# A change to a kernel

A Trainium2 kernel in Tile. Each change is traced through the code before it is run; then its result is given, and at the end why.

## The inputs

From the reference program:

~~~python
D_MODEL = 1024
BATCH = 1
SEQ = 512
DEPTH = 2
HEAD_DIM = 64
BLOCK = 128
LRU_WIDTH = D_MODEL // 2
LRU_BLOCKS = 8
LRU_BLOCK = LRU_WIDTH // LRU_BLOCKS
CONV_WIDTH = 4
LRU_C = 8.0
FOX_HEADS = (D_MODEL // 2) // HEAD_DIM
DIL_HEADS = (D_MODEL // 2) // HEAD_DIM
DIL_PATTERN = ((128, 1), (512, 4), (2048, 16))
SWA_Q_HEADS = (D_MODEL // 2) // HEAD_DIM
SWA_KV_HEADS = 2
SWA_WINDOW = 128
MEM_LEN = 256
XA_HEADS = 4
XA_HEAD_DIM = D_MODEL // XA_HEADS
D_FF = 4 * D_MODEL
ROPE_THETA = 10000.0
EPS = 1e-6
N_EVEN = (DEPTH + 1) // 2
N_ODD = DEPTH // 2
FOX_W = FOX_HEADS * HEAD_DIM
DIL_W = DIL_HEADS * HEAD_DIM
SWA_QW = SWA_Q_HEADS * HEAD_DIM
SWA_KW = SWA_KV_HEADS * HEAD_DIM
AB_IN = 2 * LRU_WIDTH + 3 * FOX_W + FOX_HEADS
AB_MIX = LRU_WIDTH + FOX_W
CD_IN = 3 * DIL_W + SWA_QW + 2 * SWA_KW
CD_MIX = DIL_W + SWA_QW
kernel_name = "hybrid_rglru_fox_dilated_swa_trunk"
_drawn_inputs = setup_inputs
def setup_inputs(seed: int = 0) -> dict:
    key = jax.random.key(seed)
    ks = iter(jax.random.split(key, 40))
    f32 = jnp.float32
    def nrm(shape, scale):
        return scale * jax.random.normal(next(ks), shape, f32)
    def gain(shape):
        return 1.0 + 0.05 * jax.random.normal(next(ks), shape, f32)
    a8 = jax.random.uniform(next(ks), (N_EVEN, LRU_WIDTH), f32, 0.9, 0.999)
    a0 = a8 ** (1.0 / LRU_C)
    lru_lambda = jnp.log(a0) - jnp.log1p(-a0)
    return {
        "x": nrm((BATCH, SEQ, D_MODEL), 1.0),
        "mem": nrm((BATCH, MEM_LEN, D_MODEL), 1.0),
        "ab_norm": gain((N_EVEN, D_MODEL)),
        "ab_w_in": nrm((N_EVEN, D_MODEL, AB_IN), D_MODEL ** -0.5),
        "ab_conv_w": nrm((N_EVEN, CONV_WIDTH, LRU_WIDTH), CONV_WIDTH ** -0.5),
        "ab_conv_b": nrm((N_EVEN, LRU_WIDTH), 0.05),
        "lru_w_a": nrm((N_EVEN, LRU_BLOCKS, LRU_BLOCK, LRU_BLOCK), LRU_BLOCK ** -0.5),
        "lru_b_a": nrm((N_EVEN, LRU_WIDTH), 0.05),
        "lru_w_i": nrm((N_EVEN, LRU_BLOCKS, LRU_BLOCK, LRU_BLOCK), LRU_BLOCK ** -0.5),
        "lru_b_i": nrm((N_EVEN, LRU_WIDTH), 0.05),
        "lru_lambda": lru_lambda,
        "fox_b_f": jax.random.uniform(next(ks), (N_EVEN, FOX_HEADS), f32, 1.0, 4.0),
        "ab_w_out": nrm((N_EVEN, AB_MIX, D_MODEL), AB_MIX ** -0.5),
        "cd_norm": gain((N_ODD, D_MODEL)),
        "cd_w_in": nrm((N_ODD, D_MODEL, CD_IN), D_MODEL ** -0.5),
        "cd_sink": nrm((N_ODD, SWA_Q_HEADS), 0.5),
        "cd_w_out": nrm((N_ODD, CD_MIX, D_MODEL), CD_MIX ** -0.5),
        "xa_norm": gain((DEPTH, D_MODEL)),
        "xa_mem_norm": gain((DEPTH, D_MODEL)),
        "xa_w_q": nrm((DEPTH, D_MODEL, D_MODEL), D_MODEL ** -0.5),
        "xa_w_kv": nrm((DEPTH, D_MODEL, 2 * D_MODEL), D_MODEL ** -0.5),
        "xa_w_o": nrm((DEPTH, D_MODEL, D_MODEL), D_MODEL ** -0.5),
        "mlp_norm": gain((DEPTH, D_MODEL)),
        "mlp_w_up": nrm((DEPTH, D_MODEL, D_FF), D_MODEL ** -0.5),
        "mlp_w_down": nrm((DEPTH, D_FF, D_MODEL), D_FF ** -0.5),
        "final_norm": gain((D_MODEL,)),
    }
def setup_inputs(seed=0):
    import zlib
    import numpy as np
    out = dict(_drawn_inputs(seed))
    spreads = {}
    factors = {'lru_b_a': 8.0,
     'lru_b_i': 8.0,
     'cd_norm': 4.137,
     'cd_sink': 37.099,
     'xa_norm': 8.0,
     'xa_mem_norm': 5.948}
    for name, (base, spread) in spreads.items():
        noise = np.random.default_rng([zlib.crc32(name.encode()), seed]).standard_normal(out[name].shape)
        drawn = base * np.exp(spread * noise) if base else spread * noise
        out[name] = __import__('jax').numpy.asarray(drawn.astype(out[name].dtype))
    for name, factor in factors.items():
        out[name] = (out[name] * factor).astype(out[name].dtype)
    return out
~~~

## The kernel

This version passes the check below. Parts that the changes do not touch are left out, as marked.

~~~python
import math
from contextlib import ExitStack
import numpy as np
import concourse.bass as bass
import concourse.tile as tile
from concourse import mybir
F32 = mybir.dt.float32
F32R = mybir.dt.float32r
BF16 = mybir.dt.bfloat16
AF = mybir.ActivationFunctionType
ALU = mybir.AluOpType
AX = mybir.AxisListType
PSUM = bass.MemoryType.PSUM
S = 512
D = 1024
MEM = 256
EPS = 1e-6
NEG = -1e30
_COLS = {}
_N = 0
for _name, _w in [
    ("ab_norm", 8), ("cd_norm", 8), ("xa_norm", 16), ("xa_mem_norm", 16), ("mlp_norm", 16),
# ... lines 23 to 27 left out
NPAR = _N
def build(ctx, tc, a):
    nc = tc.nc
    V, A, G, T, SY = nc.vector, nc.scalar, nc.gpsimd, nc.tensor, nc.sync
    cst = ctx.enter_context(tc.tile_pool(name="cst", bufs=1))
    big = ctx.enter_context(tc.tile_pool(name="big", bufs=1))
    wp = ctx.enter_context(tc.tile_pool(name="wp", bufs=3))
    wk = ctx.enter_context(tc.tile_pool(name="wk", bufs=1))
    sm = ctx.enter_context(tc.tile_pool(name="sm", bufs=4))
    psm = ctx.enter_context(tc.tile_pool(name="psm", bufs=4, space=PSUM))
    pss = ctx.enter_context(tc.tile_pool(name="pss", bufs=2, space=PSUM))
    pst = ctx.enter_context(tc.tile_pool(name="pst", bufs=1, space=PSUM))
    BUFS = {"hgh": 8, "hgl": 8, "acth": 8, "actl": 8, "qkh": 4, "qkl": 4, "vh": 4, "vl": 4,
            "kv": 8, "pth": 4, "ptl": 4}
    cnt = [0]
    def t2k(tag, dt=F32, shape=None):
        cnt[0] += 1
        return wk.tile(shape or [128, 512], dt, tag=tag, name=f"{tag}_{cnt[0]}", bufs=BUFS[tag])
    def pmm():
        cnt[0] += 1
        return psm.tile([128, 512], F32, tag="mm", name=f"mm_{cnt[0]}", bufs=3)
    def psc():
        cnt[0] += 1
        return pss.tile([128, 512], F32, tag="s", name=f"s_{cnt[0]}", bufs=2)
    def ptr():
        cnt[0] += 1
        return pst.tile([128, 512], F32, tag="t", name=f"t_{cnt[0]}", bufs=2)
    def ppv():
        cnt[0] += 1
        return pst.tile([128, 512], F32, tag="pv", name=f"pv_{cnt[0]}", bufs=1)
    def small(w, tag="sm", bufs=6, dt=F32):
        cnt[0] += 1
        return sm.tile([128, w], dt, tag=f"{tag}{w}", name=f"{tag}_{cnt[0]}", bufs=bufs)
    par = cst.tile([128, NPAR], F32, name="par")
    SY.dma_start(out=par, in_=a["par"])
    def col(name, i):
        c = _COLS[name] + i
        return par[:, c:c + 1]
    hT = big.tile([128, 8, S], F32, name="hT")
    started = []
    first = wp.tile([128, 1024], F32, tag="wr", name="wr_first", bufs=2)
# ... lines 69 to 73 left out
    ident = cst.tile([128, 128], F32, name="ident")
    SY.dma_start(out=ident, in_=a["ident"])
    ones = cst.tile([128, 2], F32R, name="ones")
# ... lines 77 to 79 left out
    ready, now = {}, [0.0]
    def step(c, f, need=(), give=()):
        return (c, f, need, give)
    def emit(s):
        c, f, need, give = s
        now[0] = max([now[0], *(ready[x] for x in need)])
        f()
        now[0] += c
        for x, late in give:
            ready[x] = now[0] + late
    def run(steps):
        for s in steps:
            emit(s)
    def merge(*lists):
        tot = [max(sum(s[0] for s in x), 1e-9) for x in lists]
        at = [0] * len(lists)
        done = [0.0] * len(lists)
        while True:
            left = [i for i in range(len(lists)) if at[i] < len(lists[i])]
            if not left:
                return
            when = {i: max([0.0, *(ready.get(x, 1e9) for x in lists[i][at[i]][2])]) for i in left}
            can = [i for i in left if when[i] <= now[0]]
            if can:
                i = min(can, key=lambda i: (done[i] + 0.5 * lists[i][at[i]][0]) / tot[i])
            else:
                i = min(left, key=lambda i: when[i])
                assert when[i] < 1e8, lists[i][at[i]][2]
            s = lists[i][at[i]]
            at[i] += 1
            done[i] += s[0]
            emit(s)
    def hi_lo(hi, lo, src, scale=None):
        if scale is None:
            A.activation(out=hi, in_=src, func=AF.Copy)
            V.tensor_tensor(out=lo, in0=src, in1=hi.bitcast(F32), op=ALU.subtract)
        else:
            A.activation(out=hi, in_=src, func=AF.Copy, scale=scale)
            V.scalar_tensor_tensor(out=lo, in0=src, scalar=scale, in1=hi.bitcast(F32),
                                   op0=ALU.mult, op1=ALU.subtract)
    def chunk(src):
        cnt[0] += 1
        i = cnt[0]
        started.append(i)
        with tc.high_priority(100 if len(started) > 4 else 0):
            raw = wp.tile([128, 1024], F32, tag="wr", name=f"wr_{i}", bufs=2)
            h = wp.tile([128, 1024], F32R, tag="wh", name=f"wh_{i}", bufs=3)
            lo = wp.tile([128, 1024], F32R, tag="wl", name=f"wl_{i}", bufs=3)
            SY.dma_start(out=raw, in_=src)
            hi_lo(h, lo, raw)
        return h, lo
    def mm3(ps, wh, wl, xh, xl, start, stop):
        T.matmul(ps, lhsT=wh, rhs=xh, start=start, stop=False)
        T.matmul(ps, lhsT=wh, rhs=xl, start=False, stop=False)
        T.matmul(ps, lhsT=wl, rhs=xh, start=False, stop=stop)
    def proj(src, xs, after, n=S, ks=range(8), need=(), give=(), bank=None):
        st = {}
        def f(k):
            def g():
                if not st:
                    st["ps"] = (bank or pmm)()[:, :n]
                    st["w"] = [c.rearrange("p (k m) -> p k m", k=8) for c in (src if type(src) is tuple else chunk(src))]
                h, lo = st["w"]
                mm3(st["ps"], h[:, k, :], lo[:, k, :], xs[k][0], xs[k][1], k == ks[0], k == ks[-1])
                if k == ks[-1]:
                    after(st["ps"])
            return g
        return [step(0.65 * n / S, f(k), need[k] if len(need) == 8 else need if k == ks[0] else (), give if k == ks[-1] else ()) for k in ks]
    def proj2(src, xs, k0, afters, need=()):
        st = {}
        def f(e, k):
            def g():
                if "w" not in st:
                    st["w"] = [c.rearrange("p (e k m) -> p e k m", e=2, k=4) for c in chunk(src)]
                if k == 0:
                    st["ps"] = pmm()
                h, lo = st["w"]
                x = xs[k0 + k]
                mm3(st["ps"], h[:, e, k, :], lo[:, e, k, :], x[0], x[1], k == 0, k == 3)
                if k == 3:
                    afters[e](st["ps"])
            return g
        return [step(0.65, f(e, k), need[k] if need else ()) for e in range(2) for k in range(4)]
    def proj_v(srcs, xs, rstd, out, nb=4, tags=("vh", "vl"), give=()):
        st = {}
        def f(kk, k2):
            def g():
                if not st:
                    st["ps"] = [pmm() for _ in range(min(nb, 3))] + [psc() for _ in range(nb - 3)]
                if k2 == 0:
                    st["w"] = [c.rearrange("p (k m) -> p k m", k=2) for c in chunk(srcs[kk])]
                h, lo = st["w"]
                k = 2 * kk + k2
                for b in range(nb):
                    c = slice(b * 128, (b + 1) * 128)
                    xh, xl = xs[k][0][:, c], xs[k][1][:, c]
                    T.matmul(st["ps"][b], lhsT=xh, rhs=h[:, k2, :], start=k == 0, stop=False)
                    T.matmul(st["ps"][b], lhsT=xh, rhs=lo[:, k2, :], start=False, stop=False)
                    T.matmul(st["ps"][b], lhsT=xl, rhs=h[:, k2, :], start=False, stop=k == 7)
                if k == 7:
                    for b in range(nb):
                        o = (t2k(tags[0], F32R), t2k(tags[1], F32R))
                        hi_lo(o[0], o[1], st["ps"][b], scale=None if rstd is None else rstd()[:, b:b + 1])
                        out.append(o)
            return g
        return [step(0.65 * nb, f(kk, k2), (), give if (kk, k2) == (3, 1) else ()) for kk in range(4) for k2 in range(2)]
    def split_h(e, gname, gi):
        h, lo = t2k("hgh", F32R), t2k("hgl", F32R)
        hi_lo(h, lo, hT[:, e, :], scale=col(gname, gi))
        return h, lo
    class Stats:
        def __init__(self, nb=4):
            cnt[0] += 1
            self.nb, self.n, self.i = nb, nb * 128, cnt[0]
            self.ssq = wk.tile([128, S], F32, tag="ssq", name=f"ssq_{self.i}", bufs=1)[:, :self.n]
        def square(self, out, src, eng):
            if eng is A:
                A.activation(out=out, in_=src, func=AF.Square)
            else:
                eng.tensor_tensor(out=out, in0=src, in1=src, op=ALU.mult)
        def add(self, e, src, sq=A, eng=G):
            n = self.n
            if e == 0:
                self.square(self.ssq, src, sq)
            elif e < 7:
                q = wk.tile([128, S], F32, tag="sq", name=f"sq_{self.i}_{e}", bufs=2)[:, :n]
                self.square(q, src, sq)
                eng.tensor_tensor(out=self.ssq, in0=self.ssq, in1=q, op=ALU.add)
                if e == 6:
                    self.a = (t2k("kv", F32R)[:, :n], t2k("kv", F32R)[:, :n])
                    hi_lo(self.a[0], self.a[1], self.ssq)
            else:
                self.b = (t2k("kv", F32R)[:, :n], t2k("kv", F32R)[:, :n])
                A.activation(out=self.b[0], in_=src, func=AF.Square)
                q = wk.tile([128, S], F32, tag="sq", name=f"sq_{self.i}_{e}", bufs=2)[:, :n]
                V.tensor_tensor(out=q, in0=src, in1=src, op=ALU.mult)
                V.tensor_tensor(out=self.b[1], in0=q, in1=self.b[0].bitcast(F32), op=ALU.subtract)
        def rstd(self):
            nb = self.nb
            ps = ptr()
            parts = (*self.a, *self.b)
            for b in range(nb):
                for i, x in enumerate(parts):
                    T.matmul(ps[:, 2 * b:2 * b + 2], lhsT=x[:, b * 128:(b + 1) * 128], rhs=ones,
                             start=i == 0, stop=i == 3)
            ms = small(4)
            V.tensor_scalar(out=ms[:, :nb], in0=ps[:, :2 * nb].rearrange("p (b t) -> p b t", t=2)[:, :, 0],
                            scalar1=1.0 / D, scalar2=EPS, op0=ALU.mult, op1=ALU.add)
            self.r = small(4, tag="rstd")
            G.tensor_tensor(out=self.r[:, :nb], in0=ms[:, :nb], in1=half_neg[:, :nb], op=ALU.pow)
            return self.r
    half_neg = cst.tile([128, 4], F32, name="half_neg")
    G.memset(half_neg, -0.5)
    def spread(r, nb=4):
        ps = ptr()
        for b in range(nb):
            T.matmul(ps[:, b * 128:(b + 1) * 128], lhsT=r[:, b:b + 1].to_broadcast([128, 128]),
                     rhs=ident, start=True, stop=True)
        return ps
    Rt = cst.tile([128, S], F32, name="Rt")
# ... lines 240 to 253 left out
    def abs_of(out, z, w, tag):
        V.tensor_scalar(out=out, in0=z, scalar1=-1.0, scalar2=None, op0=ALU.mult)
        V.tensor_tensor(out=out, in0=out, in1=z, op=ALU.max)
    def soft(p, i, ps, bias, dens, sink=None):
# ... lines 258 to 269 left out
    def to_pt(blocks, n):
        ps = ptr()
        for src, c in blocks:
            T.transpose(ps[:, c:c + 128], src, ident)
        h, lo = t2k("pth", F32R), t2k("ptl", F32R)
        hi_lo(h[:, :n], lo[:, :n], ps[:, :n])
        return h, lo
    def evac_half(y, r0, ps):
        A.activation(out=y[0][r0:r0 + 64, :], in_=ps[r0:r0 + 64, :], func=AF.Copy)
        V.tensor_tensor(out=y[1][r0:r0 + 64, :], in0=ps[r0:r0 + 64, :],
                        in1=y[0][r0:r0 + 64, :].bitcast(F32), op=ALU.subtract)
    class Head:
        def __init__(self, name, hh, qk, vs, vcol, bias, y, mask_diag=None, window=False, sink=None, need_s=(),
                     need_v=(), give_s=(), give_y=()):
            self.name, self.need_s, self.need_v, self.give_s, self.give_y = name, need_s, need_v, give_s, give_y
            self.hh, self.qk, self.vs, self.vcol, self.bias, self.y = hh, qk, vs, vcol, bias, y
            self.mask, self.window, self.sink = mask_diag, window, sink
            self.k0 = [max(0, i - 1) if window else 0 for i in range(4)]
            self.w = [128 * (i + 1 - self.k0[i]) for i in range(4)]
            self.off = [sum(self.w[:i]) for i in range(4)]
        def score(self, i):
            if i == 3:
                cnt[0] += 1
                self.P = wk.tile([128, 1280], F32, tag="p", name=f"p_{cnt[0]}", bufs=2)
# ... lines 294 to 304 left out
        def tr(self, j):
            if j == 3:
                self.pt = {}
            iq = range(j, min(4, j + 2) if self.window else 4)
            bl = []
            for i in iq:
                c = self.off[i] + (j - self.k0[i]) * 128
                bl.append((self.P[:, c:c + 128], (i - j) * 128))
            self.pt[j] = (*to_pt(bl, 128 * len(bl)), 128 * len(bl))
        def pv(self, j):
            if j == 3:
                self.po = ppv()
            h, lo, n = self.pt[j]
            v, c = self.vs()[j], self.vcol
            vh, vl = v[0][:, c:c + 128], v[1][:, c:c + 128]
            o = self.po[:, j * 128:j * 128 + n]
            kw = {"skip_group_check": True}
            T.matmul(o, lhsT=vh, rhs=h[:, :n], start=(j == 3), stop=False, **kw)
            T.matmul(o, lhsT=vh, rhs=lo[:, :n], start=False, stop=False, **kw)
            T.matmul(o, lhsT=vl, rhs=h[:, :n], start=False, stop=(j == 0), **kw)
            if j == 0:
                evac_half(self.y(), 64 * self.hh, self.po)
        def steps(self, prev):
            c = 3 / 2400.0
            s = [step(self.w[i] * c, lambda i=i: self.score(i), self.need_s if i == 3 else (),
                      [(("P", self.name, i), 4.0), *(self.give_s if i == 0 else ())]) for i in (3, 2, 1, 0)]
            if prev is None:
                return s
            t, p = prev.out_steps()
            return [t[0], s[0], t[1], p[0], s[1], t[2], p[1], s[2], t[3], p[2], s[3], p[3]]
        def out_steps(self):
            c = 3 / 2400.0
            iq = [range(j, min(4, j + 2) if self.window else 4) for j in range(4)]
            t = [step(len(iq[j]) * 0.11, lambda j=j: self.tr(j), [("P", self.name, i) for i in iq[j]],
                      [(("T", self.name, j), 2.0)]) for j in (3, 2, 1, 0)]
            p = [step(len(iq[j]) * 128 * c, lambda j=j: self.pv(j), [("T", self.name, j), *self.need_v],
                      self.give_y if j == 0 else ()) for j in (3, 2, 1, 0)]
            return t, p
        def tail(self):
            t, p = self.out_steps()
            return [t[0], t[1], p[0], t[2], p[1], t[3], p[2], p[3]]
    def add_h(e, ps):
        V.tensor_tensor(out=hT[:, e, :], in0=hT[:, e, :], in1=ps, op=ALU.add)
    def new_h(e, gname, gi, hg, st):
        if gname is not None:
            hg.append(split_h(e, gname, gi + e))
        st.add(e, hT[:, e, :])
    def out_half(src, ys, half, then=None, need=()):
        def after(e):
            def f(ps):
                add_h(e, ps)
                if then is not None:
                    then(e)
            return f
        return [proj2(src[half * 4 + e2], ys, 4 * half, (after(2 * e2), after(2 * e2 + 1)), need)
                for e2 in range(4)]
    def mixer0():
        st = Stats()
        hg = []
        w0 = tuple(wp.tile([128, 1024], F32R, tag=t, name=f"{t}_first", bufs=3) for t in ("wh", "wl"))
        for e in range(8):
            hg.append(split_h(e, "ab_norm", e))
            if e in (0, 2):
                c = slice(e * 256, e * 256 + 512)
                hi_lo(w0[0][:, c], w0[1][:, c], first[:, c])
            if e == 5:
                w1 = chunk(a["ab_w_in"][1])
        sp4 = cst.tile([128, 4], F32, name="sp4")
        sp8 = cst.tile([128, 4], F32, name="sp8")
        def softplus():
            lam = par[:, _COLS["lam"]:_COLS["lam"] + 4]
            al = small(4, tag="lru")
            abs_of(al, lam, 4, "lru")
            el = small(4, tag="lru")
            A.activation(out=el, in_=al, func=AF.Exp, scale=-1.0)
            sp = small(4, tag="lru")
            log1p_of(sp, el, 4, "lru")
# ... lines 382 to 385 left out
            V.tensor_scalar(out=sp8, in0=sp, scalar1=-8.0, scalar2=None, op0=ALU.mult)
        psu, us, gates, rs_, is_, gs, ys = {}, {}, {}, {}, {}, {}, []
        gw = []
        def conv(b):
            u = t2k("kv")
            V.tensor_tensor(out=u, in0=psu.pop(b), in1=Rt, op=ALU.mult)
            uc = t2k("kv")
            A.activation(out=uc, in_=u, func=AF.Identity, scale=col("conv_w", 12 + b), bias=col("conv_b", b))
            for sft in (1, 2, 3):
                V.scalar_tensor_tensor(out=uc[:, sft:], in0=u[:, :S - sft], scalar=col("conv_w", (3 - sft) * 4 + b),
                                       in1=uc[:, sft:], op0=ALU.mult, op1=ALU.add)
            uh, ul = t2k("pth", F32R), t2k("ptl", F32R)
            hi_lo(uh, ul, uc)
            us[b] = (uc, uh, ul)
        def gate(b):
            uc, uh, ul = us.pop(b)
            if not gw:
                gw.extend(c.rearrange("p (g m) -> p g m", g=8) for c in chunk(a["lru_w"]))
            pa = pmm()
            mm3(pa, gw[0][:, b, :], gw[1][:, b, :], uh, ul, True, True)
            r, ii = t2k("acth"), t2k("actl")
            A.activation(out=r, in_=pa, func=AF.Sigmoid, bias=col("b_a", b))
            pi = pmm()
            mm3(pi, gw[0][:, 4 + b, :], gw[1][:, 4 + b, :], uh, ul, True, True)
            A.activation(out=ii, in_=pi, func=AF.Sigmoid, bias=col("b_i", b))
            V.tensor_tensor(out=ii, in0=ii, in1=uc, op=ALU.mult)
            rs_[b], is_[b] = r, ii
        def gelu_in(b, ps):
            g = t2k("qkh" if b < 2 else "qkl")
            V.tensor_tensor(out=g, in0=ps, in1=Rt, op=ALU.mult)
            gs[b] = g
        def recur():
# ... lines 418 to 420 left out
            for b in range(4):
                th, r = t2k("kv"), rs_[b]
                A.activation(out=th, in_=r, func=AF.Tanh, scale=sp4[:, b:b + 1])
                A.activation(out=r, in_=r, func=AF.Exp, scale=sp8[:, b:b + 1])
                V.scalar_tensor_tensor(out=th, in0=r, scalar=1.0, in1=th, op0=ALU.add, op1=ALU.mult)
                V.tensor_scalar(out=r, in0=th, scalar1=-1.0, scalar2=1.0, op0=ALU.mult, op1=ALU.add)
                V.scalar_tensor_tensor(out=th, in0=r, scalar=1.0, in1=th, op0=ALU.add, op1=ALU.mult)
                mv.append(th)
            for b in range(4):
                A.activation(out=mv[b], in_=mv[b], func=AF.Sqrt)
            for b in range(4):
# ... lines 432 to 435 left out
                hi_lo(y[0], y[1], mv[b])
                ys.append(y)
        def stash(b):
            def f(ps):
                psu[b] = ps
            return f
        def u_proj(b, bank=None):
            return proj(a["ab_w_in"][b], hg, stash(b), bank=bank)
        fx = {}
        def f_proj():
            fw = cst.tile([128, 8, 16], F32R, name="fw")
            hi_lo(fw[:, :, 0:8], fw[:, :, 8:16], fraw)
            ps = pmm()
            for k in range(8):
                T.matmul(ps[:16, :], lhsT=fw[:, k, :], rhs=hg[k][0], start=(k == 0), stop=False)
                T.matmul(ps[:16, :], lhsT=fw[:, k, :], rhs=hg[k][1], start=False, stop=(k == 7))
            fx["t"] = t2k("kv")
            A.activation(out=fx["t"][:16, :], in_=ps[:16, :], func=AF.Copy)
        def f_log():
            ps = ptr()
            for b in range(4):
                T.transpose(ps[:, b * 16:(b + 1) * 16], fx["t"][:16, b * 128:(b + 1) * 128], ident[:16, :16])
            f2 = small(64, tag="f2", bufs=1)
            A.activation(out=f2, in_=ps[:, :64], func=AF.Copy)
            z = small(32, tag="f", bufs=6)
            f3 = f2.rearrange("p (b t h) -> p b t h", b=4, t=2)
            z3 = z.rearrange("p (b h) -> p b h", b=4)
            V.tensor_tensor(out=z3, in0=f3[:, :, 0, :], in1=f3[:, :, 1, :], op=ALU.add)
            V.tensor_tensor(out=z3, in0=z3, in1=st.r.rearrange("p (b o) -> p b o", o=1).to_broadcast([128, 4, 8]),
                            op=ALU.mult)
            bf = par[:, _COLS["b_f"]:_COLS["b_f"] + 8].rearrange("p (o h) -> p o h", o=1).to_broadcast([128, 4, 8])
            V.tensor_tensor(out=z3, in0=z3, in1=bf, op=ALU.add)
            az = small(32, tag="f", bufs=6)
            abs_of(az, z, 32, "f")
            A.activation(out=az, in_=az, func=AF.Exp, scale=-1.0)
            lf = small(32, tag="f", bufs=6)
            log1p_of(lf, az, 32, "f")
            V.scalar_tensor_tensor(out=lf, in0=z, scalar=0.0, in1=lf, op0=ALU.min, op1=ALU.subtract)
            fx["lf"] = tuple(small(32, tag=f"lf{i}", bufs=1, dt=F32R) for i in range(2))
            hi_lo(*fx["lf"], lf)
        ch = cst.tile([40, S], F32R, tag="chdm", name="ch")
        G.memset(ch.bitcast(F32), 0.0)
        self_ = cst.tile([40, 8], F32, name="self")
        sel = cst.tile([40, 8], F32R, name="sel")
        identb = cst.tile([128, 128], BF16, name="identb")
        cmask = cst.tile([128, 128], BF16, name="cmask")
        fraw = t2k("kv")[:, :64].rearrange("p (k m) -> p k m", k=8)
        def consts():
            trif, tri_ = (wk.tile([128, 1280], t, tag="p", name=f"tri_{t}", bufs=2) for t in (F32, F32R))
            SY.dma_start(out=trif[:, :S], in_=a["tri"])
            V.tensor_copy(tri_[:, :S], trif[:, :S])
            fx["tri"] = tri_
            SY.dma_start(out=fraw, in_=a["f_w"])
            SY.dma_start(out=self_, in_=a["sel"])
            V.tensor_copy(sel, self_)
            V.tensor_copy(identb, ident)
            cmf = t2k("kv")[:, :128]
            SY.dma_start(out=cmf, in_=a["cmask"])
            V.tensor_copy(cmask, cmf)
        def f_sum():
            ps = pmm()
            for b in range(4):
                for i, part in enumerate(fx["lf"]):
                    T.matmul(ps[:8, b * 128:], lhsT=part[:, b * 8:(b + 1) * 8], rhs=fx["tri"][:, :S - b * 128],
                             start=(b == 0 and i == 0), stop=(b == 3 and i == 1))
            A.activation(out=ch[0:8, :], in_=ps[:8, :], func=AF.Copy, scale=-8.0)
            V.scalar_tensor_tensor(out=ch[32:40, :], in0=ps[:8, :], scalar=-8.0, in1=ch[0:8, :].bitcast(F32),
                                   op0=ALU.mult, op1=ALU.subtract)
        def bias(head):
            def f():
                ps = psc()
                T.matmul(ps, lhsT=sel[:, head:head + 1].to_broadcast([40, 128]), rhs=ch, start=True, stop=True)
                B = t2k("kv")
                A.activation(out=B, in_=ps, func=AF.Copy)
                return lambda i: B[:, :128 * (i + 1)]
            return f
        qks = {}
        def qk_proj(p):
            def after(c):
                def f(ps):
                    t = t2k("kv")
                    V.tensor_tensor(out=t, in0=ps, in1=Rt, op=ALU.mult)
                    x = (t2k("qkh", F32R), t2k("qkl", F32R))
                    hi_lo(x[0], x[1], t)
                    qks.setdefault(p, []).append(x)
                return f
            need = [("S", p - 2)] if p >= 2 else ()
            return [*proj(a["ab_w_in"][8 + p], hg, after(0), need=need, give=[(("q", p), 3.0)]),
                    *proj(a["ab_w_in"][12 + p], hg, after(1), give=[(("k", p), 3.0)])]
        vs = []
        run(proj(w0, hg, stash(0)))
        for e in range(8):
            st.add(e, hT[:, e, :], sq=G, eng=V)
        run(proj(w1, hg, stash(1)))
        run(u_proj(2))
        softplus()
        consts()
        st.rstd()
        run(u_proj(3, psc))
        A.activation(out=Rt, in_=spread(st.r), func=AF.Copy)
        conv(0)
        conv(1)
        run(proj(a["ab_w_in"][4], hg, lambda ps: gelu_in(0, ps), bank=psc))
        gate(0)
        conv(2)
        f_proj()
        run(proj(a["ab_w_in"][5], hg, lambda ps: gelu_in(1, ps)))
        gate(1)
        conv(3)
        f_log()
        run(proj(a["ab_w_in"][6], hg, lambda ps: gelu_in(2, ps)))
        gate(2)
        run(proj(a["ab_w_in"][7], hg, lambda ps: gelu_in(3, ps)))
        gate(3)
        recur()
        run(proj_v(a["ab_v"], hg, lambda: st.r, vs))
        f_sum()
        run(qk_proj(0))
        yb = []
        def y_of(p):
            def f():
                while len(yb) <= p:
                    yb.append((t2k("acth", F32R), t2k("actl", F32R)))
                return yb[p]
            return f
        heads = [Head(h, h % 2, lambda p=h // 2: qks[p], lambda: vs, 128 * (h // 2), bias(h), y_of(h // 2),
                      mask_diag=lambda: (identb, cmask), need_s=[("q", h // 2), ("k", h // 2)],
                      give_s=[(("S", h // 2), 0.5)]) for h in range(8)]
        return heads, ys, yb, qk_proj
    Rm = cst.tile([128, MEM], F32, name="Rm")
    def mem_tiles():
        out = []
        for e in range(4):
            m = t2k("kv")
            SY.dma_start(out=m.rearrange("p (k s) -> p k s", k=2),
                         in_=a["memT"][e * 256:(e + 1) * 256, :].rearrange("(k p) s -> p k s", p=128))
            out.append(m)
        return [out[e // 2][:, (e % 2) * MEM:(e % 2 + 1) * MEM] for e in range(8)]
    def mem_stats():
        st = Stats(nb=2)
        for e, m in enumerate(mem_tiles()):
            st.add(e, m)
        return st
    def mem_parts(li):
        out = []
        for e, m in enumerate(mem_tiles()):
            if e % 2 == 0:
                h, lo = t2k("vh", F32R), t2k("vl", F32R)
            c = slice((e % 2) * MEM, (e % 2 + 1) * MEM)
            V.scalar_tensor_tensor(out=m, in0=m, scalar=col("xa_mem_norm", li * 8 + e), in1=Rm,
                                   op0=ALU.mult, op1=ALU.mult)
            hi_lo(h[:, c], lo[:, c], m)
            out.append((h[:, c], lo[:, c]))
        return out
    def cross(li, hg, st, mp):
        vv, ks, qs, sc, os_ = {0: [], 1: []}, {}, {}, {}, []
        def v_proj(hp):
            return proj_v(a["xa_v"][(li * 2 + hp) * 4:(li * 2 + hp) * 4 + 4], mp, None, vv[hp], nb=2,
                          tags=("kv", "kv") if hp == 0 else ("pth", "ptl"), give=[(("xv", hp), 2.5)])
        def k_proj(h):
            def after(d):
                def f(ps):
                    if d == 0:
                        ks[h] = (t2k("kv", F32R), t2k("kv", F32R))
                    hi_lo(ks[h][0][:, d * MEM:(d + 1) * MEM], ks[h][1][:, d * MEM:(d + 1) * MEM], ps)
                return f
            return [x for d in range(2) for x in proj(a["xa_k"][li * 8 + 2 * h + d], mp, after(d), n=MEM,
                                                      give=[(("xk", h, d), 2.0)])]
        def q_proj(h):
            def after(ps):
                q = (t2k("qkh", F32R), t2k("qkl", F32R))
                hi_lo(q[0], q[1], ps)
                qs.setdefault(h, []).append(q)
            return [x for d in range(2) for x in proj(a["xa_q"][li * 8 + 2 * h + d], hg, after,
                                                      give=[(("xq", h, d), 2.0)])]
        def scale():
            st.rstd()
            sc["p"], sc["n"] = small(4, tag="r16"), small(4, tag="r16")
            V.tensor_scalar(out=sc["p"], in0=st.r, scalar1=1.0 / 16, scalar2=None, op0=ALU.mult)
            V.tensor_scalar(out=sc["n"], in0=st.r, scalar1=-1.0 / 16, scalar2=None, op0=ALU.mult)
        Ps, PTs = {}, {}
        def score(h, i2):
            def f():
                if i2 == 0:
                    cnt[0] += 1
                    Ps[h] = wk.tile([128, 1280], F32, tag="p", name=f"p_{cnt[0]}", bufs=2)
                (kh, kl), q = ks[h], qs[h]
                ps = psc()
                for i in (2 * i2, 2 * i2 + 1):
                    o = ps[:, (i % 2) * MEM:(i % 2 + 1) * MEM]
                    c = slice(i * 128, (i + 1) * 128)
                    for d in range(2):
                        kc = slice(d * MEM, (d + 1) * MEM)
                        mm3(o, q[d][0][:, c], q[d][1][:, c], kh[:, kc], kl[:, kc], d == 0, d == 1)
                mx = small(2, tag="mx")
                V.tensor_reduce(out=mx, in_=ps.rearrange("p (b m) -> p b m", b=2), axis=AX.X, op=ALU.max)
                V.tensor_tensor(out=mx, in0=mx, in1=sc["n"][:, 2 * i2:2 * i2 + 2], op=ALU.mult)
                den = small(2, tag="dn")
                for i in (2 * i2, 2 * i2 + 1):
                    c = slice((i % 2) * MEM, (i % 2 + 1) * MEM)
                    A.activation(out=Ps[h][:, i * MEM:(i + 1) * MEM], in_=ps[:, c], func=AF.Exp,
                                 scale=sc["p"][:, i:i + 1], bias=mx[:, i % 2:i % 2 + 1],
                                 accum_out=den[:, i % 2:i % 2 + 1])
                V.reciprocal(out=den, in_=den)
                for i in (2 * i2, 2 * i2 + 1):
                    p = Ps[h][:, i * MEM:(i + 1) * MEM]
                    V.tensor_scalar(out=p, in0=p, scalar1=den[:, i % 2:i % 2 + 1], scalar2=None, op0=ALU.mult)
            return f
        def tr(h, m):
            def f():
                PTs[h, m] = to_pt([(Ps[h][:, i * MEM + m * 128:i * MEM + (m + 1) * 128], i * 128)
                                   for i in range(4)], 512)
            return f
        def pv(h, d):
            def f():
                po = ppv()
                vc = slice((h % 2) * 256 + d * 128, (h % 2) * 256 + (d + 1) * 128)
                for m in range(2):
                    v = vv[h // 2][m]
                    mm3(po, v[0][:, vc], v[1][:, vc], PTs[h, m][0], PTs[h, m][1], m == 0, m == 1)
                o = (t2k("acth", F32R), t2k("actl", F32R))
                hi_lo(o[0], o[1], po)
                os_.append(o)
            return f
        def sc_steps(h):
            need = [(x, h, d) for x in ("xk", "xq") for d in range(2)]
            return [step(1.28, score(h, i), need, [(("xP", h, i), 4.0)]) for i in range(2)]
        def out_steps(h):
            return [*(step(0.45, tr(h, m), [("xP", h, 0), ("xP", h, 1)], [(("xT", h, m), 2.0)]) for m in range(2)),
                    *(step(1.28, pv(h, d), [("xT", h, 0), ("xT", h, 1), ("xv", h // 2)], [(("xo", h, d), 2.0)])
                      for d in range(2))]
        for x in [k for k in ready if k[0] in ("xk", "xq", "xv", "xP", "xT", "xo")]:
            del ready[x]
        run(k_proj(0))
        run(v_proj(0))
        scale()
        run(q_proj(0))
        att = sc_steps(0)
        fill = k_proj(1)
        for h in range(1, 4):
            fill += q_proj(h)
            if h < 3:
                fill += [*(v_proj(1) if h == 1 else []), *k_proj(h + 1)]
            o = out_steps(h - 1)
            x = sc_steps(h)
            att += [o[0], o[1], o[2], o[3], *x]
        merge(att, fill)
        return os_, out_steps(3)
    def mlp(li, hg, st0, gname, gi, st):
        nhg = []
        def after_up(qd, f, hid):
            def fn(ps):
                r = t2k("kv")
                A.activation(out=r, in_=ps, func=AF.Relu)
                tg = ("acth", "actl") if qd % 2 == 0 else (("qkh", "qkl") if f < 4 else ("vh", "vl"))
                h, lo = t2k(tg[0], F32R), t2k(tg[1], F32R)
                A.activation(out=h, in_=r, func=AF.Square)
                V.tensor_tensor(out=r, in0=r, in1=r, op=ALU.mult)
                V.tensor_tensor(out=lo, in0=r, in1=h.bitcast(F32), op=ALU.subtract)
                hid.append((h, lo))
            return fn
        def after_down(qd, e):
            def fn(ps):
                t = t2k("kv")
                V.tensor_tensor(out=t, in0=ps, in1=Rt, op=ALU.mult)
                V.tensor_tensor(out=hT[:, e, :], in0=hT[:, e, :], in1=t, op=ALU.add)
                if qd == 3:
                    new_h(e, gname, gi, nhg, st)
            return fn
        for qd in range(4):
            hid = []
            for f in range(8):
                run(proj(a["mlp_up"][li * 32 + qd * 8 + f], hg, after_up(qd, f, hid)))
                if qd == 0 and f == 0:
                    st0.rstd()
                if qd == 0 and f == 2:
                    r2 = small(4, tag="r2")
                    V.tensor_tensor(out=r2, in0=st0.r, in1=st0.r, op=ALU.mult)
                    A.activation(out=Rt, in_=spread(r2), func=AF.Copy)
            for e in range(8):
                run(proj(a["mlp_down"][(li * 4 + qd) * 8 + e], hid, after_down(qd, e)))
        return nhg
    def mixer1(hg, st):
        cosR = cst.tile([128, S], F32, name="cosR")
        SY.dma_start(out=cosR, in_=a["cos"])
        sinR = cst.tile([128, S], F32, name="sinR")
        SY.dma_start(out=sinR, in_=a["sin"])
        dm = cst.tile([128, S], F32, tag="chdm", name="dm")
        SY.dma_start(out=dm, in_=a["dmask"])
        sw = cst.tile([128, 256], F32, name="sw")
        SY.dma_start(out=sw, in_=a["smask"])
        nsink = small(8, tag="sink", bufs=1)
        V.tensor_scalar(out=nsink, in0=par[:, _COLS["sink"]:_COLS["sink"] + 8], scalar1=-1.0, scalar2=None,
                        op0=ALU.mult)
        def tables():
            st.rstd()
            A.activation(out=Rt, in_=spread(st.r), func=AF.Copy)
            V.tensor_tensor(out=cosR, in0=cosR, in1=Rt, op=ALU.mult)
            V.tensor_tensor(out=sinR, in0=sinR, in1=Rt, op=ALU.mult)
        qk, raws = {}, {}
        def rope_raw(name):
            def f(ps):
                raw = t2k("kv")
                A.activation(out=raw, in_=ps, func=AF.Copy)
                swp = t2k("kv")
                for b in range(4):
                    o = b ^ 1
                    SY.dma_start(out=swp[b * 32:(b + 1) * 32, :], in_=raw[o * 32:(o + 1) * 32, :])
                raws[name] = (raw, swp)
            return f
        def rope_fin(name):
            raw, swp = raws.pop(name)
            V.tensor_tensor(out=raw, in0=raw, in1=cosR, op=ALU.mult)
            V.tensor_tensor(out=swp, in0=swp, in1=sinR, op=ALU.mult)
            V.tensor_tensor(out=raw, in0=raw, in1=swp, op=ALU.add)
            h, lo = t2k("qkh", F32R), t2k("qkl", F32R)
            hi_lo(h, lo, raw)
            qk[name] = (h, lo)
        def rope(c, name, need=()):
            fins.append(step(0.0, lambda: rope_fin(name), [("raw", name)], [(("qk", name), 3.0)]))
            return proj(a["cd_w_in"][c], hg, rope_raw(name), need=need, give=[(("raw", name), 5.0)])
        fins = []
        vd, vc = [], {}
        def v_proj(c, tags, dst):
            st = {}
            def after(ps):
                st["t"] = t2k("kv")
                V.tensor_tensor(out=st["t"], in0=ps, in1=Rt, op=ALU.mult)
            def tok():
                ps = ptr()
                for b in range(4):
                    T.transpose(ps[:, b * 128:(b + 1) * 128], st["t"][:, b * 128:(b + 1) * 128], ident)
                if tags is None:
                    h, lo = (wk.tile([128, S], F32R, tag="sq", name=f"vd_{i}", bufs=2) for i in range(2))
                else:
                    h, lo = t2k(tags[0], F32R), t2k(tags[1], F32R)
                hi_lo(h, lo, ps)
                dst.extend((h[:, b * 128:(b + 1) * 128], lo[:, b * 128:(b + 1) * 128]) for b in range(4))
            fins.append(step(0.45, tok, [("raw", c)], [(("v", c), 2.5)]))
            return proj(a["cd_w_in"][c], hg, after, give=[(("raw", c), 2.0)])
        ys = {}
        def y_of(p):
            def f():
                if p not in ys:
                    ys[p] = (t2k("acth", F32R), t2k("actl", F32R))
                return ys[p]
            return f
        heads = []
        for p in range(4):
            for hh in range(2):
                head = p + 4 * hh
                heads.append(Head((p, hh, "d"), hh, lambda p=p: (qk[f"d{p}"], qk["kd"]), lambda: vd, 0,
                                  lambda: lambda i: sw[:, 0 if i else 128:], y_of(4 + p), window=True,
                                  sink=(col("sink", head), nsink[:, head:head + 1]),
                                  need_s=[("qk", f"d{p}"), ("qk", "kd")], need_v=[("v", 13)],
                                  give_s=[(("S", f"d{p}"), 0.5)], give_y=[(("y", 4 + p), 2.0)] if hh else ()))
        for h in range(8):
            p = h // 2
            heads.append(Head((h, "c"), h % 2, lambda p=p: (qk[f"q{p}"], qk[f"k{p}"]), lambda p=p: vc[p], 0,
                              lambda: lambda i: dm[:, (3 - i) * 128:], y_of(p),
                              need_s=[("qk", f"q{p}"), ("qk", f"k{p}")], need_v=[("v", 14 + p)],
                              give_s=[(("S", f"c{p}"), 0.5)], give_y=[(("y", p), 2.0)] if h % 2 else ()))
        att, prev = [], None
        for h in heads:
            att += h.steps(prev)
            prev = h
        wo = out_half(a["cd_w_out"], ys, 1, need=[[("y", 4 + k)] for k in range(4)])
        for p in range(4):
            vc[p] = []
        def q(p, *need):
            return rope(p, f"q{p}", [("S", x) for x in need])
        def k(p, *need):
            return rope(4 + p, f"k{p}", [("S", x) for x in need])
        def v(p):
            return v_proj(14 + p, ("vh", "vl"), vc[p])
        def d(p, *need):
            return rope(8 + p, f"d{p}", [("S", x) for x in need])
        kd = rope(12, "kd")
        lead = [*kd, *d(0), *v_proj(13, None, vd), *d(1)]
        lead.insert(12, step(0.5, tables))
        fill = [*v(0), *d(2), *v(1), *d(3, "d0"), *q(0, "d1"), *k(0, "d2"), *v(2), *q(1, "d3"), *k(1, "d3"), *wo[0],
                *q(2, "c0"), *k(2, "c0"), *v(3), *q(3, "c1"), *k(3, "c1"), *wo[1], *wo[2], *wo[3]]
        merge(lead, fins[:1])
        merge([*att, *prev.tail()], fill, fins[1:])
        return ys
    for li in range(2):
        w_out = a["ab_w_out" if li == 0 else "cd_w_out"]
        if li == 0:
            heads, ya, yb, qk_proj = mixer0()
            prev = None
            wo = out_half(w_out, ya, 0)
            att = []
            for h in heads:
                att += h.steps(prev)
                prev = h
            merge([*att, *prev.tail()], [*qk_proj(1), *wo[0], *qk_proj(2), *wo[1], *qk_proj(3), *wo[2], *wo[3]])
            ys = [*ya, *yb]
            ms = mem_stats()
        else:
            ys = mixer1(hg, st)
        st, hg = Stats(), []
        wo = out_half(w_out, ys, 1 - li, lambda e: new_h(e, "xa_norm", li * 8, hg, st))
        run(wo[0])
        if li == 0:
            ms.rstd()
            A.activation(out=Rm, in_=spread(ms.r, nb=2)[:, :MEM], func=AF.Copy)
        mp = mem_parts(li)
        for x in wo[1:]:
            run(x)
        os_, last = cross(li, hg, st, mp)
        st, hg2 = Stats(), []
        def after_o(e):
            def f(ps):
                add_h(e, ps)
                new_h(e, "mlp_norm", li * 8, hg2, st)
            return f
        need = [[("xo", k // 2, k % 2)] for k in range(8)]
        wo = [proj(a["xa_w_o"][li * 8 + e], os_, after_o(e), need=need) for e in range(8)]
        merge(last, [*wo[0][:6], *wo[1][:6]])
        run([*wo[0][6:], *wo[1][6:]])
        for e in range(2, 8):
            run(wo[e])
        st2 = Stats()
        hg = mlp(li, hg2, st, "cd_norm" if li == 0 else None, 0, st2)
        st = st2
    st.rstd()
    A.activation(out=Rt, in_=spread(st.r), func=AF.Copy)
# ... lines 863 to 866 left out
def _by_col(w):
    n = w.shape[1]
    return w.reshape(8, 128, n // 128, 128).transpose(2, 1, 0, 3).reshape(n // 128, 128, 1024)
def _by_row(w):
    return w.reshape(4, 2, 128, 512).transpose(0, 2, 1, 3).reshape(4, 128, 1024)
def _by_half(w):
    return w.reshape(2, 4, 128, 4, 2, 128).transpose(0, 3, 2, 4, 1, 5).reshape(8, 128, 1024)
def _cols(v):
    return np.asarray(v).reshape(-1, 128).T
# ... lines 876 to 898 left out
def kernel(**x):
# ... lines 900 to 914 left out
    def put(name, v):
        par[:, _COLS[name]:_COLS[name] + v.shape[1]] = v
# ... lines 917 to 951 left out
    for k, v in arrays.items():
        aps[k[3:]] = nc.dram_tensor(k, v.shape, mybir.dt.from_np(v.dtype), kind="ExternalInput").ap()
    aps["out"] = nc.dram_tensor("out_0", (D, S), F32, kind="ExternalOutput").ap()
# ... lines 955 to 959 left out
~~~

## The check

Each version is built for the chip and then run in the instruction-level simulator with its race detector on. The run must end, and the outputs must be finite and agree with the reference within bounds. A version can fail by a data race, a semaphore race, a deadlock, NaN or inf, wrong values, a read of memory that it has not written, or a refusal by the build. The simulator fills memory that was never written with NaN and refuses most reads of bytes that still belong to an earlier tile. Tile gives a tile its slot at its first write; tiles of one tag take their slots in the order in which the code first writes them, while other ready work may be reordered; a deadlock over slots is found when the kernel is built.

## Change 1, to the kernel above

~~~diff
--- before.py
+++ after.py
@@ -152,12 +152,12 @@
                 if "w" not in st:
                     st["w"] = [c.rearrange("p (e k m) -> p e k m", e=2, k=4) for c in chunk(src)]
                 if k == 0:
-                    st["ps"] = pmm()
+                    st[e] = pmm()
                 h, lo = st["w"]
                 x = xs[k0 + k]
-                mm3(st["ps"], h[:, e, k, :], lo[:, e, k, :], x[0], x[1], k == 0, k == 3)
+                mm3(st[e], h[:, e, k, :], lo[:, e, k, :], x[0], x[1], k == 0, k == 3)
                 if k == 3:
-                    afters[e](st["ps"])
+                    afters[e](st[e])
             return g
         return [step(0.65, f(e, k), need[k] if need else ()) for e in range(2) for k in range(4)]
     def proj_v(srcs, xs, rstd, out, nb=4, tags=("vh", "vl"), give=()):
@@ -358,6 +358,20 @@
             return f
         return [proj2(src[half * 4 + e2], ys, 4 * half, (after(2 * e2), after(2 * e2 + 1)), need)
                 for e2 in range(4)]
+    class Both:
+        def __init__(self, x, y):
+            self.x, self.y = x, y
+        def __getitem__(self, i):
+            return self.x[i] if i < 4 else self.y[i - 4]
+    def out_late(src, ys, half, gname, gi, hg, st):
+        def then(e):
+            new_h(e, gname, gi, hg, st)
+        w = out_half(src, ys, half, then, [[("y", 4 * half + k)] for k in range(4)])
+        x = [*w[0], *w[1]]
+        first, rest = [], []
+        for i, y in enumerate(x):
+            (first if i < 12 and i % 4 < 3 else rest).append(y)
+        return first, [*rest, *w[2], *w[3]]
     def mixer0():
         st = Stats()
         hg = []
@@ -452,6 +466,9 @@
             fx["t"] = t2k("kv")
             A.activation(out=fx["t"][:16, :], in_=ps[:16, :], func=AF.Copy)
         def f_log():
+            with tc.high_priority(400):
+                f_log_()
+        def f_log_():
             ps = ptr()
             for b in range(4):
                 T.transpose(ps[:, b * 16:(b + 1) * 16], fx["t"][:16, b * 128:(b + 1) * 128], ident[:16, :16])
@@ -560,7 +577,8 @@
             return f
         heads = [Head(h, h % 2, lambda p=h // 2: qks[p], lambda: vs, 128 * (h // 2), bias(h), y_of(h // 2),
                       mask_diag=lambda: (identb, cmask), need_s=[("q", h // 2), ("k", h // 2)],
-                      give_s=[(("S", h // 2), 0.5)]) for h in range(8)]
+                      give_s=[(("S", h // 2), 0.5)],
+                      give_y=[(("y", 4 + h // 2), 2.0)] if h % 2 else ()) for h in range(8)]
         return heads, ys, yb, qk_proj
     Rm = cst.tile([128, MEM], F32, name="Rm")
     def mem_tiles():
@@ -666,10 +684,10 @@
                       for d in range(2))]
         for x in [k for k in ready if k[0] in ("xk", "xq", "xv", "xP", "xT", "xo")]:
             del ready[x]
+        run(q_proj(0))
         run(k_proj(0))
+        scale()
         run(v_proj(0))
-        scale()
-        run(q_proj(0))
         att = sc_steps(0)
         fill = k_proj(1)
         for h in range(1, 4):
@@ -816,8 +834,12 @@
         fill = [*v(0), *d(2), *v(1), *d(3, "d0"), *q(0, "d1"), *k(0, "d2"), *v(2), *q(1, "d3"), *k(1, "d3"), *wo[0],
                 *q(2, "c0"), *k(2, "c0"), *v(3), *q(3, "c1"), *k(3, "c1"), *wo[1], *wo[2], *wo[3]]
         merge(lead, fins[:1])
-        merge([*att, *prev.tail()], fill, fins[1:])
-        return ys
+        for i in range(4):
+            ready.pop(("y", i), None)
+        st1, hg1 = Stats(), []
+        wo2 = out_late(a["cd_w_out"], ys, 0, "xa_norm", 8, hg1, st1)
+        merge([*att, *prev.tail()], [*fill, *wo2[0]], fins[1:])
+        return st1, hg1, wo2
     for li in range(2):
         w_out = a["ab_w_out" if li == 0 else "cd_w_out"]
         if li == 0:
@@ -828,20 +850,21 @@
             for h in heads:
                 att += h.steps(prev)
                 prev = h
-            merge([*att, *prev.tail()], [*qk_proj(1), *wo[0], *qk_proj(2), *wo[1], *qk_proj(3), *wo[2], *wo[3]])
-            ys = [*ya, *yb]
+            ys = Both(ya, yb)
+            st, hg1 = Stats(), []
+            wo2 = out_late(w_out, ys, 1, "xa_norm", 0, hg1, st)
+            merge([*att, *prev.tail()],
+                  [*qk_proj(1), *wo[0], *qk_proj(2), *wo[1], *qk_proj(3), *wo[2], *wo[3], *wo2[0]])
             ms = mem_stats()
         else:
-            ys = mixer1(hg, st)
-        st, hg = Stats(), []
-        wo = out_half(w_out, ys, 1 - li, lambda e: new_h(e, "xa_norm", li * 8, hg, st))
-        run(wo[0])
+            st, hg1, wo2 = mixer1(hg, st)
+        hg = hg1
+        run(wo2[1][:8])
         if li == 0:
             ms.rstd()
             A.activation(out=Rm, in_=spread(ms.r, nb=2)[:, :MEM], func=AF.Copy)
+        run(wo2[1][8:])
         mp = mem_parts(li)
-        for x in wo[1:]:
-            run(x)
         os_, last = cross(li, hg, st, mp)
         st, hg2 = Stats(), []
         def after_o(e):
~~~

### Trace

1. The diff, in order.
- `proj2`: the PSUM tile moves from `st["ps"]` to `st[e]` (tag `mm`, 3 slots).
- `Both` and `out_late` are new: `out_late` splits `w[0]`, `w[1]` into `first` and `rest`.
- `f_log`: wrapped in `tc.high_priority(400)`.
- Layer 0 heads: gain `give_y=[(("y", 4 + h // 2), 2.0)]` for odd `h`.
- `cross`: order becomes q, k, scale, v.
- `mixer1`: pops `("y", 0..3)`, makes `Stats`, `hg1`, `wo2`, and merges `wo2[0]` after `fill`.
- Main loop: `wo2[0]` joins the layer 0 merge; `rest` runs around `ms.rstd()`; `mem_parts` moves after it.

2. `proj2` with `out_late`. `w[0]` is steps 0 to 7 and `w[1]` is 8 to 15. `first` holds 0,1,2, 4,5,6, 8,9,10; `rest` begins 3, 7, 11, 12. Three `mm` tiles stay open, under the keys `st[0]`, `st[1]` and the other closure's `st[0]`. Does anything take a fourth `mm` tile before step 3? In both merges `first` is last in its list; heads use `psc`, `ptr`, `ppv`; `mem_stats` uses no PSUM. Step 3 stops and evacuates e=0 before step 12 calls `pmm()`. Two weight chunks are open out of 3 slots. The keys 0 and 1 do not collide with "w". Nothing here blocks.

3. `f_log` priority. Its `t`, `f2` and `f` tiles are still first written in code order, and Tile draws the dependencies on `fx["t"]` and `st.r`. `log1p_of` is left out, but is unchanged. Priority alone alters no value.

4. Layer 0 needs. `out_late(w_out, ys, 1, ...)` needs `("y", 4..7)`, given by `pv(0)` of heads 1, 3, 5, 7. `Both[4+k]` is `yb[k]`, which exists by then, both halves emitted. Step 3 (k=3) runs after the merge, so `ready[("y", 7)]` exists. Sound in layer 0.

5. `cross` and statistics. `st.ssq` of layer 0 is created before that of `ms` but first written in `rest`, after `ms.ssq` was read at e=6, so the single `ssq` slot turns over. `scale()` now frees four `kv` tiles before `v_proj(0)` needs four, which eases the 8 slots. Q evacuation takes two of the `qkh`/`qkl` slots. No fault visible there.

6. Are the `ready` keys fresh in layer 1? Layer 0 now writes `("y", 4)` to `("y", 7)`. `cross` deletes only the x-keys, and `mixer1` does `for i in range(4): ready.pop(("y", i), None)`, which reaches only 0 to 3. So 4 to 7 enter `mixer1` with old, past times. There
`wo = out_half(a["cd_w_out"], ys, 1, need=[[("y", 4 + k)] for k in range(4)])` sits in `fill` after `*k(1, "d3")`. Its needs are met from the start. The question is whether `wo[0]` can be emitted before head `(3,1,"d")` has written `ys[7]`.

7. Merge totals. A windowed head costs 1.12 (scores) + 0.77 + 1.12 = 3.01, a "c" head 4.3; `att` is about 58.5. `fill` is 36 × 0.65 × 4 + 9 × 0.65 = 99.45. `fins[1:]` is five `tok` of 0.45 = 2.25, rope finishes costing 0. `merge` chooses the smallest `(done + 0.5c)/tot` among lists that can go. Hence the fins entries have ratios d0 0, v13 0.1, d1 0.2, v14 0.3, d2 0.4, v15 0.5, d3, q0 and k0 0.6.

8. First trips. d0 finishes at once. `att` stops at its first `pv` until v13 is emitted near fill 9.75, then at head index 2, which needs d1, until fill reaches about 20.15. At fill 20.8 q0 needs `("S","d1")`, not yet given, so `fill` is blocked too; the fins v14, d2, v15 go, and d3 about five units later. `att` resumes and gives S d1 at att 6.82.

9. Middle trips. With the latencies T+2.0 and P+4.0, a windowed head leaves about six fill steps (3.9). `fill` reaches 26.0 and blocks on `("S","d2")` until att 12.84. The raw of q0 is due five units after fill 26, roughly 3.8 units of block being available, and the raw of k0 cannot exist before fill 31.2. Two heads later `att` is at 18.86 and gives `("S","d3")`, with `fill` near 33.8, short of q1 at 36.4. So `fill` does not block at q1, and the fins q0 and k0 (ratio 0.6) stay behind a list at ratio below 0.4.

10. The critical trip. `h.steps(prev)` is `t[0], s[0], t[1], p[0], ...`. For head index 8 (`(0,"c")`), `s[0]` needs `("qk","q0")` and `("qk","k0")`, whose fins are not emitted; `att` stops at 8.96 + 7 × 1.89 + 0.11 = 22.3, with `fill` near 38. All of head `(3,1,"d")`'s `pv` steps lie behind that stop. `fill` goes on through q1 and k1 to 46.8, ratio 0.47, still under 0.6, so it is preferred to the fins.

11. Now `wo[0]`. With fresh keys, `("y", 7)` would be missing: `fill` would block, the fins q0 and k0 would be the only entries able to go, and `att` would move on. With the old keys `wo[0]` runs at 46.8 to 52. Does Python stop on `ys[7]`? Head `(3,0,"d")` emitted `pv(0)` as `p[3]` inside head index 7's steps, and `y_of(7)` then made the tiles, so the key exists. But
`A.activation(out=y[0][r0:r0 + 64, :], ...)` with `r0 = 0` wrote rows 0 to 63 only. Rows 64 to 127 are the job of `(3,1,"d")`, which is emitted later.

12. The read. k=3 gives `mm3(st[e], h[:, e, 3, :], ..., x[0], x[1], ...)` with `x = ys[7]`, all 128 partitions. The tile is in the `acth`/`actl` slots, last used by `hid` of layer 0's MLP (`qd % 2 == 0`) and by cross attention before it. Tile orders a read only after writes already traced, so the later half write is placed behind this read. Rows 64 to 127 then still carry an earlier tile's bytes. The contraction runs over partitions, as the Trainium skill's TensorE page states of `lhsT.T @ rhs`, so every output column would be contaminated.

13. Could the latency estimate be off enough to save it? A save needs `fill` to block after both raws are due, at q1; the margin is about 2.6 fill units. Had q0 and k0 come in time, balance would put y7 at att 25.7 against wo[0] at about 27.5. That is a narrow escape, resting on the left-out `score` not at all, since costs are in `steps`.

14. Weighing. PSUM banks, weight slots and statistics hold. The one fault is the unpopped `("y", 4..7)`, through which `wo[0]` reads the unwritten half of `ys[7]`. The forecast is that the simulator will refuse that read of an earlier tile's bytes.

Verdict before the run: it reads memory that it has not written, or goes out of bounds (chance of passing: 10 in 100).

### Result

The version read memory that it had not written, or went out of bounds.

~~~text
RuntimeError: Attempt to read data for sbuf tensor acth_1199_7359 (id: 1203) accessed memory that's potentially conflicting with
  - acth_793_5072 (line 45, 
~~~

## Trying a fix

Steps 6 and 10 to 12 found this fault. `acth_1199_7359` is likely the half-written `ys[7]`, and `acth_793_5072`, allocated at line 45 in `t2k`, its slot's earlier MLP tile; the message is cut there. The repair must also remove keys `("y", 4)` to `("y", 7)` before the layer 1 merge.

~~~diff
--- before.py
+++ after.py
@@ -835,5 +835,5 @@
                 *q(2, "c0"), *k(2, "c0"), *v(3), *q(3, "c1"), *k(3, "c1"), *wo[1], *wo[2], *wo[3]]
         merge(lead, fins[:1])
-        for i in range(4):
+        for i in range(8):
             ready.pop(("y", i), None)
         st1, hg1 = Stats(), []
~~~

With all eight keys fresh, `wo[0]` waits for `pv(0)` of head `(3, 1, "d")`, so both halves of `ys[7]` are traced before its read. No circular wait appears: that step needs `q0`, `k0` and `v13`, all emitted before `wo[0]`. The blocked projection holds one `mm` slot, which attention does not use. The tail with three open `mm` tiles in layer 1 remains the less tested part, but its count fits. Chance of passing: 88 in 100.

The patched version passed the check.

The run confirms that popping all eight `y` keys cures the fault; the patched version was not run on a chip. It gives up nothing of the change. One detail of the forecast is false: "all emitted before `wo[0]`". By the printed costs the finish of `k0` comes after the first three steps of `wo[0]`, whose keys are already given; only its step k=3 waits for `("y", 7)`. No other place needs mending.

## Why change 1 failed

The simulator's rule decides: it refuses most reads of bytes that still belong to an earlier tile, and it refused this one. A chip would be harmed too: the late half write is ordered after the read, and a matmul contracts over partitions, so stale rows enter the sums. In the original kernel layer 0 gave no y-keys, so `wo[0]` of layer 1 waited for the heads of its own layer.

The trace in hindsight. Step 6 decided it, by setting the surviving keys against the `pop` of 0 to 3; steps 10 to 12 led it to the half-written tile. One detail is false, though the verdict does not rest on it: steps 9 and 10 leave both the fins q0 and k0 behind, and step 11 still counts both among the entries that are left. Stepped through `merge` with the printed costs, the block on `("S","d2")` lasts about 6 units, not 3.8, so the fin of q0 is emitted inside it; only the fin of k0 is still missing when `att` stops. Recounted: `att` 58.48, `fill` 99.45, the stop at 8.96 + 13.23 + 0.11 = 22.30, and `wo[0]` from 46.8 to 52 all hold.

Steps 8 and 9 estimate the interleaving of latencies rather than run it, so the margin of about 2.6 in step 13 stays an estimate. The patched version keeps the split `out_late` order and the new order in `cross`, which settles the doubts of steps 2 and 5 for the check.

To carry over. When a change adds entries to a table that persists across layers and gates emission, list which keys survive into the next layer and compare them with the keys that the reset removes. A key left over lets a reader be emitted before its writer, and Tile then orders the write after the read.
